# A change to a kernel

A Trainium2 kernel in raw Bass. Each change is traced through the code before it is run; then its result is given, and at the end why.

## The inputs

From the reference program:

~~~python
D_MODEL = 2048
BATCH = 1
SEQ = 512
DEPTH = 1
MEM_LEN = 256
EPS = 1e-6
HG_HEADS = 6
HG_DK = 128
HG_DV = 128
HG_WIDTH = HG_HEADS * HG_DK
HG_CHUNK = 64
DIL_GROUPS = ((128, 1), (512, 4), (2048, 16))
DIL_HEADS_PER_GROUP = 4
DIL_HEADS = DIL_HEADS_PER_GROUP * len(DIL_GROUPS)
DIL_HEAD_DIM = 64
DIL_WIDTH = DIL_HEADS * DIL_HEAD_DIM
DIL_QBLOCK = 128
ALIBI_MAX = 8.0
MEM_HEADS = 4
MEM_HEAD_DIM = 128
MEM_WIDTH = MEM_HEADS * MEM_HEAD_DIM
N_BRANCH = 3
MIX_WIDTH = HG_WIDTH + DIL_WIDTH + MEM_WIDTH
N_IN = 5 * HG_WIDTH + 3 * DIL_WIDTH + MEM_WIDTH + N_BRANCH * D_MODEL
PEER_HEADS = 8
PEER_NKEYS = 128
PEER_N_EXPERTS = PEER_NKEYS * PEER_NKEYS
PEER_HALF = 128
PEER_QDIM = 2 * PEER_HALF
PEER_TOPK = 16
PEER_TBLOCK = 64
kernel_name = "hybrid_hgrn2_dilated_mem_peer_encoder"
_drawn_inputs = setup_inputs
def setup_inputs(seed: int = 0) -> dict:
    key = jax.random.key(seed)
    ks = jax.random.split(key, 20)
    f32 = jnp.float32
    def nrm(k, shape, scale):
        return jax.random.normal(k, shape, f32) * scale
    D = D_MODEL
    return {
        "x": nrm(ks[0], (BATCH, SEQ, D), 1.0),
        "mem": nrm(ks[1], (BATCH, MEM_LEN, D), 1.0),
        "g_mix": 1.0 + nrm(ks[2], (DEPTH, D), 0.02),
        "w_in": nrm(ks[3], (DEPTH, D, N_IN), D ** -0.5),
        "b_gate": nrm(ks[4], (DEPTH, N_BRANCH * D), 0.02),
        "lb_fwd_logits": nrm(ks[5], (DEPTH + 1, HG_WIDTH), 0.1),
        "lb_bwd_logits": nrm(ks[6], (DEPTH + 1, HG_WIDTH), 0.1),
        "g_hgrn": 1.0 + nrm(ks[7], (DEPTH, HG_DV), 0.02),
        "w_mem_kv": nrm(ks[8], (DEPTH, D, 2 * MEM_WIDTH), D ** -0.5),
        "g_mem": 1.0 + nrm(ks[9], (DEPTH, D), 0.02),
        "w_up": nrm(ks[10], (DEPTH, MIX_WIDTH, D), MIX_WIDTH ** -0.5),
        "w_out": nrm(ks[11], (DEPTH, D, D), D ** -0.5),
        "g_ffn": 1.0 + nrm(ks[12], (DEPTH, D), 0.02),
        "w_peer_q": nrm(ks[13], (DEPTH, D, PEER_HEADS * PEER_QDIM), D ** -0.5),
        "peer_sub_keys": nrm(ks[14], (DEPTH, 2, PEER_NKEYS, PEER_HALF), PEER_HALF ** -0.5),
        "peer_u": nrm(ks[15], (DEPTH, PEER_N_EXPERTS, D), D ** -0.5),
        "peer_v": nrm(ks[16], (DEPTH, PEER_N_EXPERTS, D), 0.5),
        "g_final": 1.0 + nrm(ks[17], (D,), 0.02),
    }
def setup_inputs(seed=0):
    import zlib
    import numpy as np
    out = dict(_drawn_inputs(seed))
    spreads = {}
    factors = {'b_gate': 5.08, 'g_hgrn': 14.327, 'g_mem': 7.655, 'g_final': 7.988, 'g_ffn': 3.147}
    for name, (base, spread) in spreads.items():
        noise = np.random.default_rng([zlib.crc32(name.encode()), seed]).standard_normal(out[name].shape)
        drawn = base * np.exp(spread * noise) if base else spread * noise
        out[name] = __import__('jax').numpy.asarray(drawn.astype(out[name].dtype))
    for name, factor in factors.items():
        out[name] = (out[name] * factor).astype(out[name].dtype)
    return out
~~~

## The kernel

This version passes the check below. Parts that the changes do not touch are left out, as marked.

~~~python
from contextlib import ExitStack
import concourse.bass as bass
from concourse import mybir
ALU = mybir.AluOpType
ACT = mybir.ActivationFunctionType
F32 = mybir.dt.float32
F32R = mybir.dt.float32r
U32 = mybir.dt.uint32
I32 = mybir.dt.int32
AX_X = mybir.AxisListType.X
P = 128
D = 2048
KT = D // P
T = 512
# ... lines 15 to 24 left out
NK = 128
LEVELS = [64, 32, 16, 8, 4, 2, 1]
HT = 8
HW = HT * P
DMW = T + 3 * P
# ... lines 30 to 45 left out
C_OUT = C_UP + KT
C_PQ = C_OUT + KT
C_U = C_PQ + 2 * PH
C_V = C_U + NK
# ... lines 50 to 58 stand in the diff
PAIRS_FROM = U_1 + U_2 + 2
PAIRS = (NK - PAIRS_FROM) // 2
SEVEN = ["11", "s2", "12", "s3", "s1", "22", "s4"]
TH = T // 2
# ... lines 63 to 66 left out
C_ID, C_ONE, C_DM = 0, P, 2 * P
# ... lines 68 to 78 left out
class Steps:
    def __init__(self, sem, names, base=0):
        self.sem, self.names, self.n = sem, list(names), len(names)
        self.where = {s: k + 1 for k, s in enumerate(self.names)}
# ... lines 83 to 88 left out
    def at(self, name, it=0):
        return it * self.n + (self.base + self.where[name])
    def wait(self, eng, name, it=0):
        eng.wait_ge(self.sem, self.at(name, it))
# ... lines 93 to 103 left out
def mem_names():
    u = [(h, tt) for h in range(MH) for tt in range(TT)]
    pe = [f"vt{h}" for h in range(MH)] + [f"sc{h}{tt}" for h, tt in u[:2]]
    for k, (h, tt) in enumerate(u):
# ... lines 108 to 114 left out
    for k, (h, tt) in enumerate(u):
        dve += steps(("rc", "sp"), k + 1) + [f"ev{h}{tt}"] + ([f"ov{h - 1}"] if h and tt == 0 else [])
        dve += steps(("mx", "nm"), k + 2)
    return pe, dve + [f"ov{MH - 1}"], [f"ex{h}{tt}" for h, tt in u]
# ... lines 119 to 128 stand in the diff
    return [e for what, e in GATHERS.get(q - ROW_LAG, []) if what == "row"]
T_READY = [8, 10, 12]
SCATTERS = [(tt, TOPK * h + k) for h in range(PH) for tt in range(TG) for k in range(TOPK)]
def key_tiles(g, tt):
# ... lines 133 to 153 left out
def hg_names():
    dve = ["par", "f0", "f1", "k0", "k1", "ks", "vn", "sc0", "sc1", "t00", "t01", "a0"]
# ... lines 156 to 176 left out
def encoder_block_kernel(nc, x_t, mem_t, const, level_mask, params, sub_keys_t,
                         w_kv, w_in, w_up, w_out, w_pq, w_u, w_v, out_t):
    ctx = ExitStack()
    with ctx:
        def sb(name, shape, dt=F32):
            return ctx.enter_context(nc.sbuf_tensor(name, shape, dt))
        def sem(name):
            return ctx.enter_context(nc.semaphore(name))
        def dram(name, shape):
            return nc.dram_tensor(name, shape, F32, kind="Internal").ap()
        gate_dram = dram("gate_scratch", [N_GATE, P, T])
        mix_dram = dram("mix_scratch", [KT, P, T])
        res_dram = dram("residual_scratch", [KT, P, T])
# ... lines 190 to 195 stand in the diff
        xhi = sb("x_hi", [P, KT, T], F32R)
        xlo = sb("x_lo", [P, KT, T], F32R)
        early_a = sb("early_mix_or_gates", [P, 2, T])
        early_b = sb("early_mix_or_one_hots", [P, 6, T])
        def early(k):
            return early_a[:, k] if k < 2 else early_b[:, k - 2]
        cst = sb("constants", [P, NCONST])
        lmask = sb("level_masks", [P, 7, P], I32)
        prm = sb("parameters", [P, NPRM])
        lbt = sb("lower_bounds", [P, HG, 4])
        small = sb("small", [P, 160])
# ... lines 207 to 209 left out
        ident = cst[:, C_ID:C_ID + P]
# ... lines 211 to 215 left out
        psum = ctx.enter_context(nc.psum_tensor("banks", [P, 8, T], F32))
        bank = [psum[:, b] for b in range(8)]
        y_sparse = psum[:, 4:8].rearrange("p a b -> p (a b)")
# ... lines 219 to 254 left out
        gates_added = [sem(f"gates_added{t}") for t in range(TG)]
        gelu_out = [sem(f"gelu_out{b}") for b in range(2)]
        residual_in = sem("residual_in")
        gates_read = [sem(f"gate_matrix_in{b}") for b in range(2)]
        gelu_in = [sem(f"gelu_in{b}") for b in range(4)]
        hid_product = sem("hid_product")
        hid_hi = sem("hid_hi")
        hid_lo = sem("hid_lo")
        y_added = sem("y_added")
        result_out = sem("result_out")
        v_moved = [sem(f"v_moved{b}") for b in range(4)]
        sparse_index = sem("sparse_index")
# ... lines 267 to 272 stand in the diff
        t_hi = sem("quarter_sum_hi")
        t_lo = sem("quarter_sum_lo")
        pair_sum = sem("pair_weight_sum")
        pair_hi = sem("pair_hi")
# ... lines 277 to 304 left out
        def square_slot(r, k, width):
            if k < KT - 1 and r < 2:
                return bank[2 + k % 4][:, 0:width]
            return nsq[:, k % 2, 0:width]
# ... lines 309 to 394 left out
        sel = a(3, TT, P)
# ... lines 396 to 398 left out
        tab = cst[:, C_DM:C_DM + 3 * DMW]
        i16 = tab[:, 0:128].bitcast(U32).rearrange("p (a b c) -> p a b c", a=TT, b=2)
        i16f = tab[:, 128:256].rearrange("p (a b c) -> p a b c", a=TT, b=2)
        best = tab[:, 256:320].rearrange("p (a b) -> p a b", a=TT)
        pos = tab[:, 320:384].bitcast(U32).rearrange("p (a b) -> p a b", a=TT)
        phi = tab[:, 384:448].bitcast(U32).rearrange("p (a b) -> p a b", a=TT)
        plo = tab[:, 448:512].bitcast(U32).rearrange("p (a b) -> p a b", a=TT)
        phif = tab[:, 512:576].rearrange("p (a b) -> p a b", a=TT)
        plof = tab[:, 576:640].rearrange("p (a b) -> p a b", a=TT)
        bsum = tab[:, 768:800]
        brcp = tab[:, 800:832]
        skt = tab[:, 1024:1024 + 2 * NK].rearrange("p (a b) -> p a b", a=2)
        eg = qpt
# ... lines 412 to 414 left out
        for n in ("t2", "t1", "t4"):
            operand_t[n] = [nc.alloc_sbuf_tensor_at(f"{n}_{part}", [P, HT, TH], F32R,
                                                    offset=arena_at + 4 * (a.at + k * HT * TH))
                            for k, part in enumerate(("hi", "lo"))]
            summed_t[n] = [a(HT, TH) for _ in range(2)]
        z75 = carve(a.at + TG * T, 2, TH)
        sums = {n: v.rearrange("p a b -> p (a b)").rearrange("p (k e) -> p k e", e=P) for n, v in
                (("s2", early_a[:]), ("s3", early_b[:, 0:2]), ("s1", early_b[:, 4:6]))}
        sums["s4"] = sums["s2"]
        t3_parts = [tab[:, 0:4 * TH].rearrange("p (k t) -> p k t", k=4),
                    early_b[:, 2:4].rearrange("p a b -> p (a b)").rearrange("p (k t) -> p k t", k=4)]
        z6_c11 = cst[:, C_SCAN:C_SCAN + 2 * TH].rearrange("p (z t) -> p z t", z=2)
        first_product = tab[:, 3 * TD:3 * TD + TH]
        quads = eg.rearrange("p a b -> p (a b)").rearrange("p (h c t) -> p c h t", h=2, c=2)
        a = Area(2 * T)
        yv = a(KT, T)
        rows = a(ROW_BUFS, D)
        htmp = lmask[:].rearrange("p a b -> p (a b)").bitcast(F32)[:, 0:2 * TD].rearrange("p (u t) -> p u t", u=2)
        gsb = early_b[:].rearrange("p a b -> p (a b)").rearrange("p (r j t) -> p r j t", r=2, j=4)
        agb = tab[:, 0:4 * TD].rearrange("p (a b) -> p a b", a=4)
        saved = rows[:, 0]
        per_token = [tab[:, 4 * TD + P * k:4 * TD + P * k + P] for k in range(5)]
# ... lines 437 to 442 stand in the diff
        one_over_d, epsilon = small[:, 74:75], small[:, 75:76]
        dsl = small[:, 8:14]
        dmx, dnm, ddd, ded, dsum = ([small[:, 80 + 32 * u + 4 * k:83 + 32 * u + 4 * k] for u in range(2)]
                                    for k in range(5))
        dzs, dw = (small[:, 16 + 4 * k:19 + 4 * k] for k in range(2))
        dmm, dz, drz = (small[:, 44 + k:45 + k] for k in range(3))
        hpar = small[:, 56:60]
        hdec = small[:, 60:68].rearrange("p (d t) -> p d t", d=2)
        bgc = small[:, 68:74].rearrange("p (u b) -> p u b", u=2)
        lbs = small[:, 80:160]
# ... lines 453 to 456 left out
        def operand_number(i, u, name):
            return 28 * i + (7 * u + SEVEN.index(name) + 1)
        def operand_slot(u, name):
            return (7 * u + SEVEN.index(name)) % 4
# ... lines 461 to 465 left out
        def _(sp):
# ... lines 467 to 475 left out
            row_pieces = v_rows.rearrange("(jb jl i) (kt d) -> jb kt i jl d", jl=HT, i=P, d=P)
# ... lines 477 to 529 left out
            assert m == 2 * C_U and p == 2 * NK
# ... lines 531 to 534 left out
            stream_values(w_v, 2 * C_V)
        @block.gpsimd
        def _(pool):
            def low_halves(first, end):
                with pool.Fori(first // 4, end // 4) as i:
                    for s in range(4):
                        pool.wait_ge(w_hi_made, 4 * i + (s + 1))
                        nc.gpsimd.tensor_tensor(wlo[s][:], raw[s][:], whi[s][:], ALU.subtract).then_inc(w_lo_made, 1)
            def odd_tiles(r, src, his, lows):
                for k in range(1, KT, 2):
                    norm[r][0].wait(pool, f"hi{k}")
                    odd_low[r].done(nc.gpsimd.tensor_tensor(lows[:, k], src[:, k], his[:, k], ALU.subtract), f"lo{k}")
# ... lines 547 to 550 left out
            odd_tiles(2, y, xhi, xlo)
            low_halves(2 * C_PQ + 4, 2 * (C_U + PAIRS_FROM))
            gate_values = gates_dram.rearrange("j i (t o) -> (j i t) o", o=1)
            def add_gate(tt, e):
                if tt == 0 and e == 0:
                    pool.wait_ge(sparse_index, N_INDEX)
                    pool.wait_ge(gates_zeroed, 16 * NK // HT)
                if e % TOPK == 0 and e:
                    pool.wait_ge(gates_added[tt], 16 * e)
                nc.gpsimd.indirect_dma_start(gate_values, bass.IndirectOffsetOnAxis(gate_index[:, tt, e:e + 1], 0),
                                             sel[:, 2, tt, e:e + 1], None, compute_op=ALU.add)\
# ... lines 562 to 586 stand in the diff
                    pool.wait_ge(w_hi_made, m + 1)
# ... lines 588 to 594 stand in the diff
            def round_half(q, s, first=False):
                act.wait_ge(w_loaded[s], 16 * q + 16)
                if not first:
                    act.wait_ge(half_done, 4 * q + (s - 3))
                A.activation(whi[s][:], raw[s][:], ACT.Copy).then_inc(w_hi_made, 1)
# ... lines 600 to 611 left out
            act.dma_start(lmask[:], level_mask).then_inc(masks_in, 16)
            act.sem_inc(acc_free, 2)
            act.sem_inc(acc2_free, 2)
            for s_ in (*gate_out, dil_out, hg_out, *gelu_out):
# ... lines 616 to 620 left out
            def square_tile(r, src, k, width):
# ... lines 622 to 624 left out
                A.activation(square_slot(r, k, width), src[:, k], ACT.Square).then_inc(squared[r], 1)
            def norm_root(r, width):
# ... lines 627 to 653 left out
            for c in range(N_KV):
# ... lines 655 to 658 left out
                A.activation(kvm[:, c], acc[c % 2][:, 0:MEM], ACT.Copy).then_inc(acc_free, 1)
# ... lines 660 to 669 left out
            with act.Fori(0, N_MQ // 2) as i:
                for u in range(2):
                    ahead(C_MQ + u, i, 2, 0)
                    chunk_ready(C_MQ + u, i, 2)
                    A.activation(qm[:, 2 * i + u], acc[u][:], ACT.Copy).then_inc(acc_free, 1)
                    ahead(C_MQ + u, i, 2, 1)
            def gate_chunk_out(n, i, per, b, waited):
                act.wait_ge(gate_out[b], waited + 16)
                A.activation(gst[:, b], acc[n % 2][:], ACT.Copy).then_inc(acc_free, 1)
# ... lines 679 to 746 left out
            act.wait_ge(gates_zeroed, 16 * NK // HT)
            act.dma_start(early_a[:], mix_dram[0:2].rearrange("k p t -> p k t")).then_inc(mix_in[0], 16)
            act.dma_start(early_b[:], mix_dram[2:HT].rearrange("k p t -> p k t")).then_inc(mix_in[0], 16)
            def hg_head(p, v, last=False):
# ... lines 751 to 753 left out
                for c in range(N_HGC - 1):
# ... lines 755 to 758 left out
                    if c == 0:
                        hd.wait_iterations(act, i)
                        A.activation(hq, a_[:], ACT.Copy).then_inc(acc_free, 1)
                    elif c == 1:
                        A.activation(hv, a_[:], ACT.Copy).then_inc(acc_free, 1)
# ... lines 764 to 826 left out
            def mix_high(k):
# ... lines 828 to 831 left out
                A.activation(xhi[:, k], mix_tile(k), ACT.Copy).then_inc(mix_hi, 1)
# ... lines 833 to 862 left out
            for k in range(KT):
# ... lines 864 to 866 left out
                A.activation(xhi[:, k], merged[:, k], ACT.Copy).then_inc(merged_hi, 1)
# ... lines 868 to 895 left out
            def query_chunk(u, i):
                chunk_ready(C_PQ + u, i, 2)
                A.activation(qpt[:, u], acc[u][:], ACT.Copy).then_inc(acc2_free, 1)
# ... lines 899 to 911 left out
            def expert_chunk(c, i, per, beside=None, after=None, staging=eg):
# ... lines 913 to 920 left out
                act.wait_ge(gelu_out[u], i * (8 * per) + 16 * (c // 2) + 16)
# ... lines 922 to 924 left out
                act.dma_start(act_dram[i * per + c], staging[:, u]).then_inc(gelu_out[u], 16)
# ... lines 926 to 930 left out
            expert_chunk(1, 0, 2, staging=early_a)
            expert_chunks(2, U_1 - 2)
            tk.wait_iterations(act, PH)
            A.activation(sel[:, 2], sel[:, 2], ACT.Exp).then_inc(gate_exp, 1)
            expert_chunks(U_1, U_2)
            def operand_hi(i, u, name):
# ... lines 937 to 941 left out
                if isinstance(n, int) and n <= 4:
# ... lines 943 to 945 left out
                A.activation(whi[operand_slot(u, name)][:], operand_source(name), ACT.Copy).then_inc(pair_hi, 1)
            def last_chunk_ahead(c, names, beside=None):
# ... lines 948 to 951 left out
                act.wait_ge(gelu_out[c % 2], 16 * (c // 2) + 16)
                A.activation(eg[:, c % 2], acc[c % 2][:], ACT.Gelu).then_inc(acc2_free, 1)
                operand_hi(0, 0, names[1])
                act.wait_ge(acc2_free, 2 * PH + c + 3)
                act.dma_start(act_dram[c], eg[:, c % 2]).then_inc(gelu_out[c % 2], 16)
            def quarter_sums_hi():
                for k, n in enumerate(("t1", "t2", "t4")):
                    act.wait_ge(t_step, T_READY[k])
                    A.activation(operand_t[n][0][:], summed_t[n][1], ACT.Copy).then_inc(t_hi, 1)
            def third_sum_hi():
                act.wait_ge(half_done, 2 * (C_U + PAIRS_FROM) - 1)
                for k in range(2):
                    A.activation(xhi[:, 4 * k:4 * k + 4, TH:T], t3_parts[k], ACT.Copy).then_inc(t_hi, 1)
            quarter_sums_hi()
# ... lines 966 to 978 stand in the diff
                    load_gelu((k + 4) // 8, (k + 4) % 8)
            def value_hi(s):
                act.wait_ge(w_loaded[s], 16 * (2 * C_V // 4) + 16)
                act.wait_ge(pair_done, 7 * PAIRS - 3 + s)
                A.activation(whi[s][:], raw[s][:], ACT.Copy).then_inc(w_hi_made, 1)
            def load_residual(part):
                act.dma_start(yv[:, HT * part:HT * part + HT], res_dram[HT * part:HT * part + HT].rearrange("k p t -> p k t"))\
                    .then_inc(residual_in, 16)
            def pair(i, u, last=False):
# ... lines 988 to 994 left out
                if last:
                    for t in range(TG):
# ... lines 997 to 1001 left out
                A.activation(first_product, bank[4][:, 0:TH], ACT.Copy).then_inc(pair_copied, 1)
# ... lines 1003 to 1010 left out
                act.wait_ge(gelu_out[0], 64 * i + 16 * (PAIRS_FROM // 2 + u) + 16)
                gelu(quads[:, 0, 0], z6_c11[:, 1])
                if last:
# ... lines 1014 to 1016 left out
                    for k in range(2):
                        act.wait_ge(hid_product, k + 1)
# ... lines 1019 to 1039 left out
                gelu(eg.rearrange("p a b -> p (a b)")[:, TH:3 * TH], eg.rearrange("p a b -> p (a b)")[:, TH:3 * TH])
                act.wait_ge(pair_gelu, 12 * i + (3 * (u + 1) + 3))
                for b in range(2):
                    act.dma_start(act_dram[8 * i + (PAIRS_FROM + 2 * u + b)].rearrange("p (h t) -> p h t", h=2), quads[:, b])                        .then_inc(gelu_out[b], 16)
# ... lines 1044 to 1055 left out
            for b in range(2):
                act.wait_ge(gelu_out[b], 16 * (NK // 2) + 16)
            def sub_block(s, par, prepare, more):
                for x in range(KT):
                    if prepare and x in PREPARED_AT:
                        k = PREPARED_AT.index(x)
                        hidden(s + 1, k, 1 - par)
                        if k < 4:
                            load_gelu(s + 1, k + 4)
                        elif more:
                            load_gelu(s + 2, k - 4)
                        if more and k % 4 == 3:
                            load_gates(s + 2, k // 4)
# ... lines 1069 to 1075 stand in the diff
                            round_half((2 * C_V + KT * s + x + 4) // 4, (x + 4) % 4)
                        act.wait_ge(y_added, KT * s + x + 1)
                        square_tile(3, yv, x, T)
                    elif isinstance(s, int):
                        m = 2 * C_V + KT * s + x + 4
                        round_half(m // 4, m % 4)
                    else:
                        round_half((s - par) * 4 + m // 4, m % 4)
            with act.Fori(0, 7) as i:
                for par in range(2):
                    sub_block(2 * i + par, par, True, True)
# ... lines 1087 to 1090 left out
            for k in range(0, KT, 2):
                norm[3][1].wait(act, f"xn{k + 1}")
                act.dma_start(out_t[k:k + 2].rearrange("k p t -> p k t"), yv[:, k:k + 2]).then_inc(result_out, 16)
            act.wait_ge(result_out, 16 * (KT // 2))
        @block.vector
        def _(dve):
# ... lines 1097 to 1106 left out
            def sum_tile(r, k, width):
                dve.wait_ge(squared[r], k + 1)
                if k == 0:
                    V.tensor_copy(nrm[:, 0:width], square_slot(r, 0, width)).then_inc(summed[r], 1)
# ... lines 1111 to 1310 left out
            def hg_head(pair, v, last=False):
                i = 2 * pair + v
                hd.done(V.tensor_copy(hpar, lbt[:, i]), "par")
                for d in range(2):
                    dve.wait_ge(acc_free, pair * (2 * N_H) + (C_H + N_H * v + 2 + d + 3))
                    hd.wait(dve, "par", i)
# ... lines 1317 to 1349 left out
                for l in range(7):
# ... lines 1351 to 1356 left out
                    def half(ap, odd):
                        return ap.rearrange("p (m c) -> p m c", c=2 * L)[:, :, L * odd:L * odd + L]
# ... lines 1359 to 1412 left out
            def mix_low(k):
                dve.wait_ge(mix_hi, k + 1)
                V.tensor_tensor(xlo[:, k], mix_tile(k), xhi[:, k], ALU.subtract).then_inc(mix_lo, 1)
# ... lines 1416 to 1424 left out
            def merged_low(k):
                dve.wait_ge(merged_hi, k + 1)
                V.tensor_tensor(xlo[:, k], merged[:, k], xhi[:, k], ALU.subtract).then_inc(merged_lo, 1)
# ... lines 1428 to 1457 left out
            def residual_tile(u, i, last=False):
# ... lines 1459 to 1461 left out
                V.tensor_tensor(y[:, 2 * i + u], xres[:, u], acc[u][:], ALU.add).then_inc(out_read, 1)
                if not last:
                    dve.wait_ge(squared[2], 2 * i + (u + 1))
                    dve.wait_ge(summed[2], 2 * i + (u + 1))
                    V.tensor_tensor(nrm, nrm, square_slot(2, u, T), ALU.add).then_inc(summed[2], 1)
# ... lines 1467 to 1474 left out
            with dve.Fori(0, PH) as i:
# ... lines 1476 to 1513 left out
                tk.done(V.tensor_tensor(sel[:, 2, :, bass.ds(TOPK * i, TOPK)], best,
                                        best[:, :, 0:1].broadcast_to([P, TT, TOPK]), ALU.subtract), "sub")
# ... lines 1516 to 1521 left out
                for p, f in ((0, phif), (1, plof)):
# ... lines 1523 to 1530 left out
                    tk.done(V.reduce_sum(sel[:, p, :, bass.ds(TOPK * i, TOPK)], eq2, AX_X), f"out{p}")
            dve.wait_ge(gate_exp, 1)
            e = sel[:, 2].rearrange("p a (h k) -> p (a h) k", k=TOPK)
            V.reduce_sum(bsum, e, AX_X).then_inc(gate_soft, 1)
# ... lines 1535 to 1540 left out
                dve.wait_ge(sparse_index, n)
            index_step(1, V.tensor_tensor(hid_sparse, ident, iota, ALU.mult))
            index_step(2, V.reduce_sum(small[:, 79:80], hid_sparse, AX_X))
            for t in range(TG):
# ... lines 1545 to 1554 stand in the diff
            index_step(13, V.tensor_copy(v_index, hid_sparse))
            index_step(14, V.tensor_scalar(act_sparse, hid_sparse, float(T), small[:, 78:79], ALU.mult, ALU.add))
            index_step(15, V.tensor_copy(act_index, act_sparse))
            index_step(16, V.tensor_copy(gate_sparse, sel[:, 2, TT - 1]))
# ... lines 1559 to 1565 left out
            (h11, h12, h21, h22), (l11, l12, l21, l22) = ([quarter(v, a_, b) for a_ in range(2) for b in range(2)]
                                                          for v in (xhi, xlo))
            other = summed_t["t4"][0]
            quarter_step(V.tensor_tensor(other, l22, l12, ALU.subtract))
            for k, part in enumerate(t3_parts):
                four = slice(4 * k, 4 * k + 4)
                quarter_step(V.tensor_tensor(part, h22[:, four], h12[:, four], ALU.subtract))
                quarter_step(V.tensor_tensor(part, part, other[:, four], ALU.add))
            t1, t2, t4 = (summed_t[n][1] for n in ("t1", "t2", "t4"))
            quarter_step(V.tensor_tensor(other, l12, l11, ALU.subtract))
            quarter_step(V.tensor_tensor(t1, h12, h11, ALU.subtract))
            quarter_step(V.tensor_tensor(t1, t1, other, ALU.add))
            assert step[0] == T_READY[0]
            quarter_step(V.tensor_tensor(t2, h22, t1, ALU.subtract))
            quarter_step(V.tensor_tensor(t2, t2, l22, ALU.add))
            assert step[0] == T_READY[1]
            quarter_step(V.tensor_tensor(t4, h21, t2, ALU.subtract))
            quarter_step(V.tensor_tensor(t4, t4, l21, ALU.add))
            assert step[0] == T_READY[2]
            for k, n in enumerate(("t1", "t2", "t4")):
                dve.wait_ge(t_hi, k + 1)
                V.tensor_tensor(operand_t[n][1][:], summed_t[n][1], operand_t[n][0][:], ALU.subtract).then_inc(t_lo, 1)
            def third_sum_low():
                for k in range(2):
                    dve.wait_ge(t_hi, 4 + k)
                    V.tensor_tensor(xlo[:, 4 * k:4 * k + 4, TH:T], t3_parts[k], xhi[:, 4 * k:4 * k + 4, TH:T],
                                    ALU.subtract).then_inc(t_lo, 1)
# ... lines 1593 to 1610 left out
            def operand_lo(i, u, name):
                dve.wait_ge(pair_hi, operand_number(i, u, name))
                s = operand_slot(u, name)
                V.tensor_tensor(wlo[s][:], operand_source(name), whi[s][:], ALU.subtract).then_inc(pair_lo, 1)
# ... lines 1615 to 1622 left out
            def pair(i, u, last=False, between=lambda k: None):
# ... lines 1624 to 1627 left out
                def stored(b):
                    dve.wait_ge(gelu_out[b], 64 * i + 16 * (PAIRS_FROM // 2 + u) + 16)
                def add(out, x, banks):
                    V.tensor_tensor(out, x, banks, ALU.add).then_inc(pair_out, 1)
# ... lines 1632 to 1640 left out
                add(z6_c11, first_product.unsqueeze(1).broadcast_to([P, 2, TH]), both(5))
# ... lines 1642 to 1651 left out
                add(z75, z6_c11[:, 0:1].broadcast_to([P, 2, TH]), both(6))
                stored(1)
                result(2)
                add(quads[:, 1, 1], z75[:, 0], bank[6][:, TH:T])
# ... lines 1656 to 1662 left out
                    between(2)
                done(7)
                stored(0)
                add(eg.rearrange("p a b -> p (a b)")[:, TH:3 * TH].rearrange("p (z t) -> p z t", z=2), z75, both(7))
                if not last:
                    operand_lo(*following, "s3")
            def product(s, k):
                dve.wait_ge(gates_read[k // 4], 16 * s + 16)
# ... lines 1671 to 1680 stand in the diff
                    product(0, 0)
                    product(0, 1)
                for k in ((), (0, 1), (2, 3, 4, 5))[part]:
                    low_part(0, k, 0)
                    product(0, k + 2)
            with dve.Fori(0, PAIRS // 4 - 1) as i:
                for u in range(4):
                    pair(i, u)
            for u in range(4):
# ... lines 1690 to 1709 stand in the diff
                    if s == 0 and x % HT == 0:
                        dve.wait_ge(residual_in, 16 * (x // HT) + 16)
                    if s < 15 and x in PREPARED_AT:
                        product(s + 1, PREPARED_AT.index(x))
                    dve.wait_ge(half_done, 2 * C_V + q + 1)
                    if s:
                        dve.wait_ge(y_added, q + 1 - KT)
                    if s == 15 and x == 0:
                        dve.wait_ge(sparse_turned, 1)
# ... lines 1719 to 1727 stand in the diff
                        add_row(e)
                    if s == 15 and x < KT - 1:
                        sum_tile(3, x, T)
            norm_rest(3, yv, T, P_FIN)
        @block.tensor
        def _(pe):
            M = nc.tensor
            def pe_loop(first, end):
                return nc.Fori(first, end, engines=bass.OrderedEngineSet([mybir.EngineType.PE]), hint_back_edge=True)
            def half(m, s, out, tiles, k0, first, last, his=xhi, los=xlo, ready=None, width=T):
                pe.wait_ge(w_lo_made, m + 1)
                for k in tiles:
                    if ready is not None:
                        ready(k0 + k)
                    h, l = (v[:, k0 + k] if width == T else v[:, k0 + k, 0:width] for v in (his, los))
                    f, e = first and k == tiles[0], last and k == tiles[-1]
                    M.matmul(out, whi[s][:, k], h, start=f, stop=False)
                    M.matmul(out, whi[s][:, k], l, start=False, stop=False)
                    ins = M.matmul(out, wlo[s][:, k], h, start=False, stop=e)
                return ins
            def chunk_half(n, i, per, x, width=T, halves=1, **operands):
                s = (2 * n + x) % 4
                ins = half(i * (2 * per) + (2 * n + x), s, acc[n % 2][:, 0:width], list(range(8)), 8 * x, x == 0,
# ... lines 1751 to 1760 left out
            def mean_of_squares(r, width, sums):
                last = square_slot(r, KT - 1, width)
# ... lines 1763 to 2034 left out
            def product_of(i, u, name, out, k0, b0, his=xhi, los=xlo):
# ... lines 2036 to 2038 left out
                for k in range(HT):
                    h, l = his[:, k0 + k, cols], los[:, k0 + k, cols]
                    M.matmul(out, whi[s][:, k], h, start=k == 0, stop=False)
                    M.matmul(out, whi[s][:, k], l, start=False, stop=False)
                    ins = M.matmul(out, wlo[s][:, k], h, start=False, stop=k == HT - 1)
# ... lines 2044 to 2067 left out
            def sub_block_products(s, par):
                first = isinstance(s, int) and s == 0
                for x in range(KT):
                    if not (first and x < 4):
                        pe.wait_ge(y_added, KT * s + (x - 3))
                    if not first and x == 0:
                        pe.wait_ge(hid_lo, 8 * s + 8)
                    if isinstance(s, int) and s == 15 and x == 2:
                        pe.wait_ge(sparse_saved, 4)
# ... lines 2077 to 2084 stand in the diff
            sub_block_products(1, 1)
            with pe_loop(1, 7) as i:
                for par in range(2):
                    sub_block_products(2 * i + par, par)
# ... lines 2089 to 2092 left out
def _constants():
# ... lines 2094 to 2098 left out
    for g, dil in enumerate(DILATIONS):
# ... lines 2100 to 2110 left out
    for l, L in enumerate(LEVELS):
# ... lines 2112 to 2114 left out
def kernel(**inputs):
# ... lines 2116 to 2122 left out
    def rows(v):
# ... lines 2124 to 2165 left out
~~~

## The check

Each version is built for the chip and then run in the instruction-level simulator with its race detector on. The run must end, and the outputs must be finite and agree with the reference within bounds. A version can fail by a data race, a semaphore race, a deadlock, NaN or inf, wrong values, a read of memory that it has not written, or a refusal by the build. The simulator fills memory that was never written with NaN and refuses most reads of bytes that still belong to an earlier tile.

## Change 1, to the kernel above

~~~diff
--- before.py
+++ after.py
@@ -50,9 +50,13 @@
 HALVES = 2 * (C_V + NK)
 U_1, U_2 = 14, 8
 TD = T - P
+EXTRA = 16
+TV = TD - EXTRA
+E_GROUPS = P // EXTRA
+E_SLOTS = P // E_GROUPS
 TG = TD // P
 NE = NK * NK
-HID_BLOCK = 32
+HID_BLOCK = 16
 ROW_BUFS = 3
 ROW_LAG = 3
 N_INDEX = 16
@@ -119,10 +123,12 @@
 PREPARED_AT = [0, 2, 4, 6, 8, 10, 12, 13]
 def gathers_at():
     at = {}
+    for j in range(E_SLOTS):
+        at.setdefault((2 * j) // 3, []).append(("extra_act", j))
     for e in range(P):
-        at.setdefault(1 + e if e < HID_BLOCK else 33 + (3 * (e - HID_BLOCK)) // 2, []).append(("act", e))
-    for e in range(P):
-        at.setdefault(36 + (3 * e) // 2, []).append(("row", e))
+        at.setdefault(12 + (4 * e) // 3, []).append(("act", e))
+    for n in range(E_SLOTS + P):
+        at.setdefault(13 + (3 * n) // 2, []).append(("row", n))
     return at
 GATHERS = gathers_at()
 def rows_added_at(q):
@@ -190,6 +196,7 @@
         act_dram = dram("gelu_scratch", [NK, P, T])
         gates_dram = dram("gate_matrix_scratch", [NK, P, TD])
         v_rows = dram("expert_rows_scratch", [NE, D])
+        extra_dram = dram("extra_tokens_scratch", [3, EXTRA, P])
         raw = [sb(f"w_raw{s}", [P, HT, P]) for s in range(4)]
         whi = [sb(f"w_hi{s}", [P, HT, P], F32R) for s in range(4)]
         wlo = [sb(f"w_lo{s}", [P, HT, P], F32R) for s in range(4)]
@@ -267,6 +274,12 @@
         act_in = [sem(f"act_in{b}") for b in range(P // HID_BLOCK)]
         rows_in = [sem(f"rows_in{b}") for b in range(ROW_BUFS)]
         rows_added = sem("rows_added")
+        extra_out = sem("extra_tokens_out")
+        extra_in = sem("extra_tokens_in")
+        extra_act_in = sem("extra_act_in")
+        extra_hid = sem("extra_hid")
+        extra_saved = sem("extra_sums_saved")
+        extra_turned = sem("extra_sums_turned")
         sparse_saved = sem("sparse_saved")
         sparse_turned = sem("sparse_turned")
         t_step = sem("quarter_sum_step")
@@ -437,6 +450,13 @@
         v_index, act_index = (per_token[k].bitcast(U32) for k in range(2))
         gate_sparse, act_sparse, hid_sparse = per_token[2:5]
         gate_index = tab[:, 4 * TD + 5 * P:4 * TD + (5 + TG) * P].bitcast(U32).rearrange("p (a b) -> p a b", a=TG)
+        per_extra = tab[:, 4 * TD + (5 + TG) * P:4 * TD + (5 + TG) * P + 6 * EXTRA]\
+            .rearrange("p (k j) -> p k j", j=EXTRA)
+        extra_index, extra_act_index = (per_extra[:, k].bitcast(U32) for k in range(2))
+        extra_gate, extra_act, extra_hidden, group_ones = (per_extra[:, k] for k in range(2, 6))
+        extra_numbers = lmask[:].rearrange("p a b -> p (a b)")[:, 0:2 * P].bitcast(U32).rearrange("p (a b) -> p a b", a=2)
+        extra_sums = [early_a[:].rearrange("p a b -> p (a b)"), eg.rearrange("p a b -> p (a b)")]
+        extra_turns = [bank[2 + h][:, TD:T].rearrange("p (k t) -> p k t", t=EXTRA) for h in range(2)]
         gate_place = sw.rearrange("p a b c -> p (a b c)")[:, 0:TG * P].rearrange("p (a b) -> p a b", a=TG)
         mxs = small[:, 0:8]
         rms = [small[:, 24 + TT * r:24 + TT * r + TT] for r in range(4)]
@@ -562,25 +582,39 @@
                     .then_inc(gates_added[tt], 16)
             for tt, e in SCATTERS:
                 add_gate(tt, e)
+            last_tokens = slice(P - EXTRA, P)
+            for k, v in enumerate((extra_numbers[last_tokens, 0], extra_numbers[last_tokens, 1])):
+                pool.dma_start(extra_dram[k].bitcast(U32), v).then_inc(extra_out, 16)
+            pool.dma_start(extra_dram[2], sel[last_tokens, 2, TG - 1]).then_inc(extra_out, 16)
+            pool.wait_ge(extra_out, 48)
+            by_group = extra_dram.rearrange("k t (g j) -> (t g) k j", j=E_SLOTS)
+            pool.dma_start(per_extra[:, 0:3], by_group).then_inc(extra_in, 16)
             low_halves(2 * C_V, 2 * C_V + 4)
             act_values = act_dram.rearrange("j i (t o) -> (j i t) o", o=1)
+            def gather_extra_act(j):
+                if j == 0:
+                    pool.wait_ge(extra_in, 16)
+                    for b in range(2):
+                        pool.wait_ge(gelu_out[b], 16 * (NK // 2) + 16)
+                nc.gpsimd.indirect_dma_start(extra_act[:, j:j + 1], None, act_values,
+                                             bass.IndirectOffsetOnAxis(extra_act_index[:, j:j + 1], 0))\
+                    .then_inc(extra_act_in, 16)
             def gather_act(e):
                 if e == 0:
                     pool.wait_ge(sparse_index, N_INDEX)
-                    for b in range(2):
-                        pool.wait_ge(gelu_out[b], 16 * (NK // 2) + 16)
                 nc.gpsimd.indirect_dma_start(act_sparse[:, e:e + 1], None, act_values,
                                              bass.IndirectOffsetOnAxis(act_index[:, e:e + 1], 0))\
                     .then_inc(act_in[e // HID_BLOCK], 16)
-            def gather_row(e):
-                if e == 0:
+            def gather_row(n):
+                if n == 0:
                     for b in range(4):
                         pool.wait_ge(v_moved[b], 16 * (2 * NK // 4))
-                if e >= ROW_BUFS:
-                    pool.wait_ge(rows_added, e - ROW_BUFS + 1)
-                nc.gpsimd.indirect_dma_start(rows[:, e % ROW_BUFS], None, v_rows,
-                                             bass.IndirectOffsetOnAxis(v_index[:, e:e + 1], 0))\
-                    .then_inc(rows_in[e % ROW_BUFS], 16)
+                if n >= ROW_BUFS:
+                    pool.wait_ge(rows_added, n - ROW_BUFS + 1)
+                e = n - E_SLOTS
+                index = extra_index[:, n:n + 1] if e < 0 else v_index[:, e:e + 1]
+                nc.gpsimd.indirect_dma_start(rows[:, n % ROW_BUFS], None, v_rows, bass.IndirectOffsetOnAxis(index, 0))\
+                    .then_inc(rows_in[n % ROW_BUFS], 16)
             for q in range(2 * NK):
                 m = 2 * C_V + 4 + q
                 if m < HALVES:
@@ -588,7 +622,7 @@
                     nc.gpsimd.tensor_tensor(wlo[m % 4][:], raw[m % 4][:], whi[m % 4][:], ALU.subtract)\
                         .then_inc(w_lo_made, 1)
                 for what, e in GATHERS.get(q, []):
-                    (gather_act if what == "act" else gather_row)(e)
+                    {"act": gather_act, "extra_act": gather_extra_act, "row": gather_row}[what](e)
         @block.scalar
         def _(act):
             A = nc.scalar
@@ -966,13 +1000,13 @@
             last_chunk_ahead(PAIRS_FROM - 2, ("11", "s2"))
             last_chunk_ahead(PAIRS_FROM - 1, ("12", "s3"), third_sum_hi)
             def load_gates(s, r):
-                act.dma_start(gsb[:, r], gates_dram[bass.ds(8 * s + 4 * r, 4)].rearrange("j p t -> p j t"))\
+                act.dma_start(gsb[:, r, :, 0:TV], gates_dram[bass.ds(8 * s + 4 * r, 4)][:, :, 0:TV].rearrange("j p t -> p j t"))\
                     .then_inc(gates_read[r], 16)
             def load_gelu(s, k):
-                act.dma_start(agb[:, k % 4], act_dram[8 * s + k, :, 0:TD]).then_inc(gelu_in[k % 4], 16)
+                act.dma_start(agb[:, k % 4, 0:TV], act_dram[8 * s + k, :, 0:TV]).then_inc(gelu_in[k % 4], 16)
             def hidden(s, k, half):
                 act.wait_ge(hid_product, 8 * s + (k + 1))
-                A.activation(xhi[:, 8 * half + k, 0:TD], htmp[:, k % 2], ACT.Copy).then_inc(hid_hi, 1)
+                A.activation(xhi[:, 8 * half + k, 0:TV], htmp[:, k % 2, 0:TV], ACT.Copy).then_inc(hid_hi, 1)
             def hidden_first(k):
                 hidden(0, k, 0)
                 if k >= 2:
@@ -1069,7 +1103,7 @@
                     m = 2 * C_V + KT * par + x + 4
                     if isinstance(s, int) and s == 15:
                         if x == 0:
-                            act.wait_ge(rows_added, P)
+                            act.wait_ge(rows_added, E_SLOTS + P)
                             for c in range(4):
                                 A.activation(saved[:, T * c:T * c + T], bank[4 + c], ACT.Copy).then_inc(sparse_saved, 1)
                         if x < KT - 4:
@@ -1545,10 +1579,14 @@
                 index_step(3 + t, V.tensor_scalar(small[:, 68 + t:69 + t], small[:, 79:80], float(P * t), None, ALU.add))
             index_step(6, V.scalar_tensor_tensor(gate_place, sel[:, 1, 0:TG], float(P), sel[:, 0, 0:TG],
                                                  ALU.mult, ALU.add))
+            V.tensor_copy(extra_numbers[:, 0], gate_place[:, TG - 1])
+            V.tensor_scalar(extra_numbers[:, 1], gate_place[:, TG - 1], float(T), small[:, 68 + TG - 1:69 + TG - 1],
+                            ALU.mult, ALU.add)
             for t in range(TG):
                 index_step(7 + t, V.tensor_scalar(gate_place[:, t], gate_place[:, t], float(TD), small[:, 68 + t:69 + t],
                                                   ALU.mult, ALU.add))
             index_step(10, V.tensor_copy(gate_index, gate_place))
+            V.reduce_sum(group_ones, ident.rearrange("p (t g) -> p t g", g=E_GROUPS), AX_X)
             index_step(11, V.tensor_scalar(small[:, 78:79], small[:, 79:80], float(TD), None, ALU.add))
             index_step(12, V.scalar_tensor_tensor(hid_sparse, sel[:, 1, TT - 1], float(P), sel[:, 0, TT - 1],
                                                   ALU.mult, ALU.add))
@@ -1671,10 +1709,10 @@
                 dve.wait_ge(gelu_in[k % 4], 32 * s + 16 * (k // 4 + 1))
                 if not (isinstance(s, int) and s == 0 and k < 2):
                     dve.wait_ge(hid_lo, 8 * s + (k - 1))
-                V.tensor_tensor(htmp[:, k % 2], agb[:, k % 4], gsb[:, k // 4, k % 4], ALU.mult).then_inc(hid_product, 1)
+                V.tensor_tensor(htmp[:, k % 2, 0:TV], agb[:, k % 4, 0:TV], gsb[:, k // 4, k % 4, 0:TV], ALU.mult).then_inc(hid_product, 1)
             def low_part(s, k, half):
                 dve.wait_ge(hid_hi, 8 * s + (k + 1))
-                V.tensor_tensor(xlo[:, 8 * half + k, 0:TD], htmp[:, k % 2], xhi[:, 8 * half + k, 0:TD], ALU.subtract)\
+                V.tensor_tensor(xlo[:, 8 * half + k, 0:TV], htmp[:, k % 2, 0:TV], xhi[:, 8 * half + k, 0:TV], ALU.subtract)\
                     .then_inc(hid_lo, 1)
             def first_hidden(part):
                 if part == 0:
@@ -1690,20 +1728,31 @@
                 pair(PAIRS // 4 - 1, u, u == 3, first_hidden)
             for k in range(6, 8):
                 low_part(0, k, 0)
-            def add_row(e):
-                dve.wait_ge(rows_in[e % ROW_BUFS], 16 * (e // ROW_BUFS) + 16)
-                if e % HID_BLOCK == 0:
+            def add_row(n):
+                dve.wait_ge(rows_in[n % ROW_BUFS], 16 * (n // ROW_BUFS) + 16)
+                e = n - E_SLOTS
+                if n == 0:
+                    dve.wait_ge(extra_act_in, 16 * E_SLOTS)
+                    V.tensor_tensor(extra_hidden, extra_act, extra_gate, ALU.mult).then_inc(extra_hid, 1)
+                    dve.wait_ge(extra_hid, 1)
+                if n == E_SLOTS:
+                    dve.wait_ge(rows_added, n)
+                    for h in range(2):
+                        V.tensor_copy(extra_sums[h], y_sparse[:, h * HW:h * HW + HW]).then_inc(extra_saved, 1)
+                    dve.wait_ge(extra_saved, 2)
+                if e >= 0 and e % HID_BLOCK == 0:
                     block = slice(e, e + HID_BLOCK)
                     dve.wait_ge(act_in[e // HID_BLOCK], 16 * HID_BLOCK)
                     V.tensor_tensor(hid_sparse[:, block], act_sparse[:, block], gate_sparse[:, block], ALU.mult)\
                         .then_inc(sparse_index, 1)
                     dve.wait_ge(sparse_index, N_INDEX + 1 + e // HID_BLOCK)
-                if e == 0:
-                    V.tensor_scalar(y_sparse, rows[:, 0], hid_sparse[:, 0:1], None, ALU.mult).then_inc(rows_added, 1)
+                hid = extra_hidden[:, n:n + 1] if e < 0 else hid_sparse[:, e:e + 1]
+                if n == 0 or e == 0:
+                    V.tensor_scalar(y_sparse, rows[:, n % ROW_BUFS], hid, None, ALU.mult).then_inc(rows_added, 1)
                 else:
-                    dve.wait_ge(rows_added, e)
-                    V.scalar_tensor_tensor(y_sparse, rows[:, e % ROW_BUFS], hid_sparse[:, e:e + 1], y_sparse,
-                                           ALU.mult, ALU.add).then_inc(rows_added, 1)
+                    dve.wait_ge(rows_added, n)
+                    V.scalar_tensor_tensor(y_sparse, rows[:, n % ROW_BUFS], hid, y_sparse, ALU.mult, ALU.add)\
+                        .then_inc(rows_added, 1)
             for s in range(16):
                 for x in range(KT):
                     q = KT * s + x
@@ -1719,9 +1768,13 @@
                         for k in range(KT):
                             ins = V.tensor_tensor(yv[:, k, TD:T], yv[:, k, TD:T],
                                                   y_sparse[:, P * k:P * k + P], ALU.add)
+                        dve.wait_ge(extra_turned, 1)
+                        for h in range(2):
+                            extra = yv[:, HT * h:HT * h + HT, TV:TD]
+                            ins = V.tensor_tensor(extra, extra, extra_turns[h], ALU.add)
                         ins.then_inc(sparse_saved, 1)
                         dve.wait_ge(sparse_saved, 5)
-                    V.tensor_tensor(yv[:, x, 0:TD], yv[:, x, 0:TD], bank[x % 4][:, 0:TD], ALU.add).then_inc(y_added, 1)
+                    V.tensor_tensor(yv[:, x, 0:TV], yv[:, x, 0:TV], bank[x % 4][:, 0:TV], ALU.add).then_inc(y_added, 1)
                     if s < 15 and x - 1 in PREPARED_AT:
                         low_part(s + 1, PREPARED_AT.index(x - 1), (s + 1) % 2)
                     for e in rows_added_at(q):
@@ -2077,8 +2130,14 @@
                         for k in range(KT):
                             ins = M.transpose(y_sparse[:, P * k:P * k + P], saved[:, P * k:P * k + P], ident)
                         ins.then_inc(sparse_turned, 1)
+                    if isinstance(s, int) and s == 14 and x == 2:
+                        pe.wait_ge(extra_saved, 2)
+                        for k in range(KT):
+                            ins = M.matmul(extra_turns[k // HT][:, k % HT], extra_sums[k // HT][:, P * (k % HT):P * (k % HT) + P],
+                                           group_ones, start=True, stop=True)
+                        ins.then_inc(extra_turned, 1)
                     m = KT * s + (2 * C_V + x)
-                    half(m, (2 * C_V + x) % 4, bank[x % 4][:, 0:TD], list(range(8)), 8 * par, True, True, width=TD,
+                    half(m, (2 * C_V + x) % 4, bank[x % 4][:, 0:TV], list(range(8)), 8 * par, True, True, width=TV,
                          ready=(lambda k: pe.wait_ge(hid_lo, k + 1)) if first and x == 0 else None)\
                         .then_inc(half_done, 1)
             sub_block_products(0, 0)
~~~

### Trace

1. Hunks in order.
 - Constants: EXTRA=16, TV=384-16=368, E_GROUPS=8, E_SLOTS=16, HID_BLOCK 32 to 16.
 - `gathers_at`: adds `extra_act`; rows now number 144.
 - `extra_dram` [3,16,128] in DRAM; six semaphores, and four more in `act_in` (4 to 8).
 - Views: `per_extra` in `tab`, `extra_numbers` in `lmask`, `extra_sums` in `early_a` and `eg`, `extra_turns` in banks 2 and 3, columns 384:512.
 - Pool: three DMAs out, one back, the new gathers.
 - ACT: load and hidden widths 368; `rows_added` wait 144.
 - DVE: three index instructions, products at 368, `add_row` over 144 rows, extra adds at s=15.
 - PE: 16 matmuls at s=14, x=2; half products at width 368.

2. Shapes and placement. `per_extra` starts at 4*384+8*128=2560 and ends at 2656; `tab` has 3*(512+384)=2688 columns, so it fits. `agb` ends at 1536, and `first_product` covers 1152:1408. `extra_numbers` is columns 0:256 of the 896 of `lmask`. `extra_turns[h]` is 8*16=128 columns, exactly 384:512. No SBUF tensor is added.

3. Do the index values name the right tokens? `last_tokens` is partitions 112:128 of tile 2, tokens 368 to 383, equal to TV:TD. The act number is expert*512+token, below 2^24, so exact in fp32. `by_group` puts token t, group g on partition 8t+g with 16 entries; `group_ones` is 1 where p//8 equals the column. The sum over groups is right, and the matmul gives [feature, token], which matches the `yv` layout.

4. Are the DVE index values visible? `extra_numbers` reads `gate_place` after `index_step(6)`, which waits on its own number, and `small[:, 70]` after step 5. The later numbered steps increment `sparse_index` behind the new writes on DVE's strict FIFO, and Pool waits for 16. The in-place write of `gate_place[:, TG - 1]` comes after DVE's waits in `index_step(7)` and `index_step(8)`, whose counted instructions follow its readers on the same queue. This closes.

5. Gather schedule. Extra act 0..15 sit at q=0..10; row 0 at q=13. The last row, n=143, is at 13+214=227 and is added at 230, before q=240. Act e=127 is at 12+169=181. Block start e=112 needs act 127 (q=181) and row 128 (q=205): ordered. `rows_added` counts 1..144, and row n waits for n-2. `sparse_index` goes to 16+8 with waits 17..24. The `gelu_out` wait moved to extra act 0, ahead of every act gather on the queue. No cycle appears.

6. Are `early_a` and `eg` free at n=16? DVE has then waited `extra_act_in`, whose gathers come after Pool's wait for both final `gelu_out` values, so the stores from `quads` have ended. `y_sparse` is restarted at e=0 by `tensor_scalar` after `extra_saved` 2. Nothing stale remains.

7. Who overwrites `extra_numbers`? `htmp` is `lmask` columns 0:768, and `product(0, 0)` writes `htmp[:, 0, 0:368]`, covering all 256 columns of `extra_numbers`. Pool reads them with `pool.dma_start(extra_dram[k].bitcast(U32), v).then_inc(extra_out, 16)`. Only Pool waits on `extra_out`. DVE's `product(0, 0)` waits `gates_read[0]` and `gelu_in[0]`. Those can at best carry the completion of the scatters (the ACT lines after `if last:` are left out), and the new DMAs are issued after the last scatter, with semaphores of their own. The first DVE wait behind them is `extra_act_in`, in `add_row(0)`, later than the product. The printed lines show no order between this DMA read and the DVE write.

8. PE at s=14, x=2 writes banks 2 and 3. Is bank 3 idle? PE has waited `y_added >= 16*14-1 = 223`, meaning the adds of q=0..222 are done. q=222 used bank 2, so bank 2 is free. q=223 used bank 3, and its add `bank[x % 4][:, 0:TV]` may still be running. `extra_saved >= 2` was met near q=40 and orders nothing here. The matmuls with k=8..15 write bank 3, columns 384 on, all 128 partitions, against a DVE read of bank 3. The columns differ, but the Trainium skill's PSUM page says two engines on one bank and quadrant collide even at disjoint columns.

9. Data of `extra_turns` afterwards: later products in banks 2 and 3 use `start=True`, which clears bits but not data in columns 384:512. The sums survive until s=15.

10. DVE at s=15, x=0 (q=240) reads `extra_turns[0]` and `[1]` after waiting `half_done` for q=240 and `sparse_turned`. `sparse_turned` comes from PE at x=2, immediately before its product q=242 into bank 2. PE's wait for q=242 was `y_added >= 239`, already met. So PE streams 24 matmuls into bank 2 while DVE does sixteen adds and then reads bank 2. For q=243 the wait is 240, also met before this DVE block, so bank 3 can be written as it is read. `extra_turned` lies a whole sub-block earlier and holds nothing off. This is a second unordered bank pair.

11. Deadlock check there: PE raises `sparse_turned` before q=242, behind waits for `y_added` 239 and `sparse_saved` 4 that do not need DVE's adds at q=240, and `extra_turned` came at s=14. `sparse_saved` reaches 5 by DVE's own last add. No cycle. The semaphore total is partly left out, so the ten added cannot be counted against the 256 on the core, of which some are reserved.

12. Weighing: values, gathers and counts agree. Three places lack an order: the `lmask` DMA read against `product(0, 0)`, bank 3 at s=14, and banks 2 and 3 at s=15. The first is met earliest and overlaps in the very same bytes; the bank pairs are met later. The forecast is a data race.

Verdict before the run: it fails with a data race (chance of passing: 14 in 100).

### Result

The version failed with a data race.

~~~text
RaceCondition: Single-core race (core 0)
WRITE(level_masks) without proper synchronization with prior op READ(level_masks) that updates extra_tokens_out to 16, but this WRITE only waited on extra_tokens_out >= 0. The prior op is SDMA packets on SWDGE queue 0 (qPoolDynamic) engines 0,1,2,3,4,5,6,7,8,9,10,11,12,13,14,15 (#384 on engine 0).
Prior Instruction I-2653 :  PL DMACopy out=[dt.uint32@extra_tokens_scratch_set:[[128, 16], [1, 128]]] in=[dt.uint32@level_masks_set+100352:[[896, 16], [1, 128]]] queue=qPoolDynamic mode=Copy oob_is_err=True cce_op=AluOpType.bypass single_packet=False ant_dge_precooked=False  update:S[extra_tokens_out]+=16
Current Instruction I-10425 : DVE TensorTensor wait:S[gelu_in0]>=16 out=[dt.float32@level_masks_set:[[896, 128], [1, 368]]] in=[dt.float32@constants_set+256:[[3616, 128], [1, 368]], dt.float32@early_mix_or_one_hots_set:[[3072, 128], [1, 368]]] op=AluOpType.mult  update:S[hid_product]++1
~~~

## Trying a fix

Step 7: I-2653 reads `level_masks` from word 128, `extra_numbers[:, 1]`; I-10425 writes its first 368 words, having waited on `extra_tokens_out` only for 0. `product(0, 0)` needs 48; whether `load_residual` overwrites `sel`, read by the third DMA, rests on left-out lines, so it gets the wait too. Steps 8 and 10 need bank waits.

~~~diff
--- before.py
+++ after.py
@@ -1017,4 +1017,5 @@
                 A.activation(whi[s][:], raw[s][:], ACT.Copy).then_inc(w_hi_made, 1)
             def load_residual(part):
+                act.wait_ge(extra_out, 48)
                 act.dma_start(yv[:, HT * part:HT * part + HT], res_dram[HT * part:HT * part + HT].rearrange("k p t -> p k t"))\
                     .then_inc(residual_in, 16)
@@ -1717,4 +1718,5 @@
             def first_hidden(part):
                 if part == 0:
+                    dve.wait_ge(extra_out, 48)
                     product(0, 0)
                     product(0, 1)
@@ -2131,6 +2133,8 @@
                             ins = M.transpose(y_sparse[:, P * k:P * k + P], saved[:, P * k:P * k + P], ident)
                         ins.then_inc(sparse_turned, 1)
+                        pe.wait_ge(sparse_saved, 5)
                     if isinstance(s, int) and s == 14 and x == 2:
                         pe.wait_ge(extra_saved, 2)
+                        pe.wait_ge(y_added, KT * s)
                         for k in range(KT):
                             ins = M.matmul(extra_turns[k // HT][:, k % HT], extra_sums[k // HT][:, P * (k % HT):P * (k % HT) + P],
~~~

All three outgoing DMAs finish before `htmp` or `yv` is written. `y_added` at 224 frees bank 3, and `sparse_saved` at 5 holds the product of q=242 until the extra sums are read. None of the awaited work needs the held work, so no cycle shows. What remains is a left-out reuse of `tab`, `eg` or `early_a`, or the simulator's view of columns kept beside products with `start=True`. A pass is more likely than not. Chance of passing: 77 in 100.

The patched version passed the check.

The pass confirms that the reported pair is ordered, and the patch cures that fault; it was not run on a chip. One reading was wrong: "from word 128, `extra_numbers[:, 1]`". 100352 = 112 × 896, so I-2653 starts in column 0: `extra_numbers[:, 0]`. The wait in `load_residual` rests on left-out lines. No run tested that wait or the bank waits alone. Holding q=242 gives up its overlap with DVE's sparse and extra adds at s=15, x=0.

## Why change 1 failed

The message states the deciding rule: an engine's write must be synchronized with the earlier DMA that reads its bytes. The Trainium skill's DMA page adds that only the full completion count shows a DMA has finished. Before the change no such DMA read the bytes that became `htmp`.

A chip can be harmed: a late copy would send products to DRAM in place of expert and activation numbers, and the gathers would use them as indices (not run).

The trace in hindsight. The forecast was right, and step 7 decided it.

Step 7 has one false detail: "The first DVE wait behind them is `extra_act_in`". Pool makes the first value low halves after its own `extra_out` wait. PE's `w_lo_made` wait and DVE's `half_done` wait at q=0 therefore already follow the copies. In `add_row(0)`, at q=16, `rows_in` is also waited on first. All of these come after `product(0, 0)`, so the finding stands.

Step 6 shows only that the `quads` stores ended; it does not test the earlier `early_a` readers. Step 7 marks its left-out ACT lines.

Steps 8 and 10 recount correctly (223, 239, 240, 24 matmuls). The message reached neither overlap. The patched version orders both, so its pass does not show whether the check would have refused them.

To carry over. When a change parks data in a buffer that another view later overwrites, check that each engine write over the parked bytes follows, directly or through another engine, the completion of every DMA that reads those bytes (here shown by a wait for the full completion count).
